# A change to a kernel

A Trainium2 kernel in raw Bass for eight cores. Each change is traced through the code before it is run; then its result is given, and at the end why.

## The inputs

From the reference program:

~~~python
D_MODEL = 1024
BATCH = 8
SEQ = 4096
DEPTH = 1
GRID_W = 64
CTX_LEN = 256
FOURIER_WIDTH = D_MODEL // 2
FOURIER_GROUPS = 4
FOURIER_GROUP_DIM = FOURIER_WIDTH // FOURIER_GROUPS
LRU_WIDTH = D_MODEL
LRU_HEADS = 8
LRU_HEAD_DIM = LRU_WIDTH // LRU_HEADS
LRU_CONV_W = 4
LRU_C = 8.0
N_DIR = 2
D_FF = 2816
N_MOD = 6
RMS_EPS = 1e-6
IN_WIDTH = FOURIER_WIDTH + 2 * LRU_WIDTH + 2 * D_MODEL
def setup_inputs(seed: int = 0) -> dict:
    key = jax.random.key(seed)
    ks = jax.random.split(key, 24)
    f32 = jnp.float32
    L, D, R, F = DEPTH, D_MODEL, LRU_WIDTH, FOURIER_WIDTH
    def nrm(k, shape, scale):
        return jax.random.normal(k, shape, f32) * scale
    a_target = jax.random.uniform(ks[12], (L, N_DIR, R), f32, 0.9, 0.999)
    sig = a_target ** (1.0 / LRU_C)
    lru_lambda = jnp.log(sig) - jnp.log1p(-sig)
    return {
        "x": nrm(ks[0], (BATCH, SEQ, D), 1.0),
        "c": nrm(ks[1], (BATCH, D), 1.0),
        "ctx": nrm(ks[2], (BATCH, CTX_LEN, D), 1.0),
        "c_ctx": nrm(ks[3], (D,), 1.0),
        "mod_w": nrm(ks[4], (L, D, N_MOD * D), 0.5 * D ** -0.5),
        "mod_b": nrm(ks[5], (L, N_MOD * D), 0.02),
        "norm1_g": 1.0 + nrm(ks[6], (L, D), 0.02),
        "norm2_g": 1.0 + nrm(ks[7], (L, D), 0.02),
        "w_in": nrm(ks[8], (L, D, IN_WIDTH), D ** -0.5),
        "lru_conv_w": nrm(ks[9], (L, LRU_CONV_W, R), LRU_CONV_W ** -0.5),
        "lru_conv_b": nrm(ks[10], (L, R), 0.02),
        "lru_ga_w": nrm(ks[11], (L, N_DIR, LRU_HEADS, LRU_HEAD_DIM, LRU_HEAD_DIM), LRU_HEAD_DIM ** -0.5),
        "lru_ga_b": nrm(ks[13], (L, N_DIR, R), 0.02),
        "lru_gx_w": nrm(ks[14], (L, N_DIR, LRU_HEADS, LRU_HEAD_DIM, LRU_HEAD_DIM), LRU_HEAD_DIM ** -0.5),
        "lru_gx_b": nrm(ks[15], (L, N_DIR, R), 0.02),
        "lru_lambda": lru_lambda,
        "w_fourier": nrm(ks[16], (L, F, D), F ** -0.5),
        "w_lru_out": nrm(ks[17], (L, R, D), R ** -0.5),
        "w_o": nrm(ks[18], (L, D, D), D ** -0.5),
        "ffn_w_up": nrm(ks[19], (L, D, 2 * D_FF), D ** -0.5),
        "ffn_conv_w": nrm(ks[20], (L, 3, 3, 2 * D_FF), 1.0 / 3.0),
        "ffn_conv_b": nrm(ks[21], (L, 2 * D_FF), 0.02),
        "ffn_w_down": nrm(ks[22], (L, D_FF, D), D_FF ** -0.5),
        "final_g": 1.0 + nrm(ks[23], (D,), 0.02),
    }
~~~

## The kernel

This version passes the check below. Parts that the changes do not touch are left out, as marked.

~~~python
import itertools
import numpy as np
import ml_dtypes
import concourse.bass as bass
import concourse.mybir as mybir
from concourse.bass_utils import run_bass_kernel_spmd
AF = mybir.ActivationFunctionType
ALU = mybir.AluOpType
F32 = mybir.dt.float32
BF16 = mybir.dt.bfloat16
SB_BASE = 16640
SB_END = 229344
# ... lines 13 to 23 left out
    def wait_ge(self, sem, v):
        if v > 0 and self.passed.get(sem, 0) < v:
            self.passed[sem] = v
            self.e.wait_ge(SEM[sem], v + BASE.get(sem, 0))
# ... lines 28 to 30 left out
def inc(name, n=1):
    COUNT[name] += n
    return SEM[name], n
def build_program():
    nc = bass.Bass("TRN2", target_bir_lowering=False)
    def din(name, shape, dt=F32):
        return nc.dram_tensor(name, list(shape), dt, kind="ExternalInput").ap()
    x_d = din("x", [NTOK, D])
    ctx_d = din("ctx", [NCTX, D])
    cvec_d = din("cvec", [128, 8, 2])
    modw_d = din("mod_w", [D, 6 * D])
    modb_d = din("mod_b", [128, 48])
    n1g_d = din("n1g", [128, 8])
    n2g_d = din("n2g", [128, 8])
    fg_d = din("final_g", [1, D])
    win_d = din("w_in", [D, 4608])
    lcw_d = din("lcw", [128, 8, 4])
    lcb_d = din("lcb", [128, 8])
    ga_d = din("ga", [128, 2048])
    gx_d = din("gx", [128, 2048])
    gab_d = din("gab", [128, 2, 8])
    gxb_d = din("gxb", [128, 2, 8])
    lam_d = din("lam", [128, 2, 8])
    wf_d = din("w_f", [512, D])
    wr_d = din("w_r", [D, D])
    wo_d = din("w_o", [D, D])
    wu_d = din("w_up", [D, 2 * DFF])
    fcq_d = din("fcq", [128, 44, 64])
    fbq_d = din("fbq", [128, 44, 4])
    i32_d = din("i32", [128, 32], BF16)
    wd_d = din("w_down", [DFF, D])
    idf_d = din("identf", [128, 128])
    idb_d = din("identb", [128, 128], BF16)
    cc_d = din("cc", [128, 384], BF16)
    fk_d = din("fk", [128, 128], BF16)
    ft_d = din("ft", [128, 17, 512], BF16)
    out_d = nc.dram_tensor("out", [NTOK, D], F32, kind="ExternalOutput").ap()
    row_s = nc.dram_tensor("row_s", [2, D], F32, kind="Internal").ap()
    wf_s = nc.dram_tensor("wf_s", [4, 128, 1024], BF16, kind="Internal").ap()
    wr_s = nc.dram_tensor("wr_s", [4, 128, 2048], BF16, kind="Internal").ap()
    wo_s = nc.dram_tensor("wo_s", [4, 128, 2048], BF16, kind="Internal").ap()
    wu_s = nc.dram_tensor("wu_s", [22, 128, 2048], BF16, kind="Internal").ap()
    wd_s = nc.dram_tensor("wd_s", [2, 128, 22, 512], BF16, kind="Internal").ap()
    zf_s = nc.dram_tensor("zf_s", [NTOK, 512], BF16, kind="Internal").ap()
# ... lines 75 to 81 stand in the diff
    class Alloc:
        def __init__(self, off):
            self.off = off
        def __call__(self, name, shape, dtype):
            n = 2 if dtype == BF16 else 4
            for d in shape[1:]:
                n *= d
            off, self.off = self.off, self.off + (n + 63) // 64 * 64
            assert self.off <= SB_END, (name, self.off)
            return nc.alloc_sbuf_tensor_at(name, list(shape), dtype, offset=off)
    sb = Alloc(SB_BASE)
    identf = sb("identf", [128, 128], F32)
    identb = sb("identb", [128, 128], BF16)
    cc = sb("cc", [128, 384], BF16)
    modc = sb("modc", [128, 48, 2], F32)
    S1 = sb("S1", [128, 2, 8], F32)
    B1 = sb("B1", [128, 2, 8], F32)
    S2 = sb("S2", [128, 8], F32)
    B2 = sb("B2", [128, 8], F32)
    n1g = sb("n1g", [128, 8], F32)
    n2g = sb("n2g", [128, 8], F32)
    lcw = sb("lcw", [128, 8, 4], F32)
    lcb = sb("lcb", [128, 8], F32)
    gab = sb("gab", [128, 2, 8], F32)
    gxb = sb("gxb", [128, 2, 8], F32)
    cneg = sb("cneg", [128, 2, 8], F32)
    cnegh = sb("cnegh", [128, 2, 8], F32)
    H0 = sb("H0", [128, 2, 8], F32)
    FBQ = sb("FBQ", [128, 44, 4], F32)
    I32 = sb("I32", [128, 32], BF16)
    small = sb("small", [128, 64], F32)
    CV = sb("CV", [128, 8, 2], F32)
    SCB = sb("SCB", [128, 8, 2], BF16)
    MODB = sb("MODB", [128, 48], F32)
    GC = sb("GC", [128, 2, 8], F32)
    EPS_AP = sb("EPS_AP", [128, 1], F32)
# ... lines 118 to 126 left out
    DYN = (sb.off + 63) // 64 * 64
    HB = [Alloc(DYN + 8192 * i)(f"HB{i}", [128, 8, 512], BF16) for i in range(NB)]
    R_OFF = DYN + 65536
    al = Alloc(R_OFF)
    ZXH = al("ZXH", [128, 4100], BF16)
    late_off = al.off
    WLF = [al("WLF0", [128, 8, 128], BF16)]
    WLR = [al("WLR0", [128, 8, 128], BF16)]
    kU_off = al.off
    WLF.append(al("WLF1", [128, 8, 128], BF16))
    WLR.append(al("WLR1", [128, 8, 128], BF16))
    WLX = al("WLX", [128, 8, 128], BF16)
    WLY = al("WLY", [128, 8, 128], BF16)
    lru_off = al.off
    LU = al("LU", [128, 4096], F32)
    LUB = al("LUB", [128, 4096], BF16)
    LSET = [(al(f"LR{i}", [128, 1024], F32), al(f"LI{i}", [128, 1024], F32), al(f"LA{i}", [128, 1024], F32)) for i in range(2)]
    LDG = al("LDG", [128, 2, 4, 128], BF16)
    LCAR = al("LCAR", [128, 16], F32)
    GTL = al("GTL", [128, 4096], BF16)
    GR = [al(f"GR{i}", [128, 512], F32) for i in range(4)]
    y_off = al.off
    LH1 = al("LH1", [128, 4096], F32)
    LHB = al("LHB", [128, 1024], F32)
    LSET.append((al("LR2", [128, 1024], F32), al("LI2", [128, 1024], F32), al("LA2", [128, 1024], F32)))
    Y = Alloc(y_off)("Y", [128, 4, 4096], BF16)
    SEM.clear()
    BASE.clear()
    COUNT.clear()
    free = []
    def need(names, soft=False):
        for n in names.split():
            handle, total = free.pop() if free and not soft else (nc.alloc_semaphore(name=n), 0)
            SEM[n], BASE[n], COUNT[n] = handle, total, total
    def over(names):
# ... lines 162 to 168 stand in the diff
        with nc.Block() as block:
            if pe:
                @block.tensor
                def _(e):
                    pe(Q(e, passed["pe"]))
            if act:
                @block.scalar
                def _(e):
                    act(Q(e, passed["act"]))
            if dve:
                @block.vector
                def _(e):
                    dve(Q(e, passed["dve"]))
            if pool:
                @block.gpsimd
                def _(e):
                    pool(Q(e, passed["pool"]))
            if sp:
                @block.sync
                def _(e):
                    sp(Q(e, passed["sp"]))
    def act_norm_stats(q, i, xt, junk):
        e, sc = q.e, small[:, (2 * i) % 64:(2 * i) % 64 + 2]
        e.activation(out=junk[:], in_=xt, func=AF.Square, accum_out=sc[:, 0:1]).then_inc(*inc("n_sum"))
        q.wait_ge("n_sum", i + 1)
        e.activation(out=sc[:, 1:2], in_=sc[:, 0:1], func=AF.Sqrt, bias=EPS_AP[:, 0:1], scale=1.0 / D).then_inc(*inc("n_rms"))
    def dve_norm_scale(q, i, xt, xs):
        e, sc = q.e, small[:, (2 * i) % 64:(2 * i) % 64 + 2]
        q.wait_ge("n_rms", i + 1)
        e.reciprocal(out=sc[:, 1:2], in_=sc[:, 1:2]).then_inc(*inc("n_rcp"))
        q.wait_ge("n_rcp", i + 1)
        q.wait_ge("n_tr", 2 * (i - 1))
        e.tensor_scalar(out=xs[i % 2][:], in0=xt, scalar1=sc[:, 1:2], scalar2=None, op0=ALU.mult).then_inc(*inc("n_xs"))
    def pe_norm_transpose(q, i, xs, banks, evicted):
        e = q.e
        q.wait_ge("n_xs", i + 1)
        for half in range(2):
# ... lines 206 to 210 left out
    def act_norm_evict(q, i, scol, bcol, dst, bank):
        q.wait_ge("n_tr", 2 * i + 1)
        for kc in range(4):
            ins = q.e.activation(out=dst(kc), in_=ps[bank][:, kc * 128:(kc + 1) * 128], func=AF.Identity,
                                 bias=bcol[:, kc:kc + 1], scale=scol[:, kc:kc + 1])
        ins.then_inc(*inc("n_eva"))
    def dve_norm_evict(q, i, scol, bcol, dst, bank):
        q.wait_ge("n_tr", 2 * i + 2)
        for kc in range(4, 8):
            ins = q.e.tensor_scalar(out=dst(kc), in0=ps[bank][:, (kc - 4) * 128:(kc - 3) * 128], scalar1=scol[:, kc:kc + 1],
                                    scalar2=bcol[:, kc:kc + 1], op0=ALU.mult, op1=ALU.add)
        ins.then_inc(*inc("n_evd"))
    need("modin silu modmm modcp lamt")
# ... lines 224 to 230 left out
    al = Alloc(lru_off)
# ... lines 232 to 236 left out
    al = Alloc(lru_off + 52480 + 4096)
# ... lines 238 to 242 left out
    def sp_mod(q):
# ... lines 244 to 246 left out
        for dst, src in ((identf, idf_d), (identb, idb_d), (cc, cc_d), (n1g, n1g_d), (n2g, n2g_d), (lcw, lcw_d), (lcb, lcb_d),
                         (gab, gab_d), (gxb, gxb_d), (cneg, lam_d), (I32, i32_d), (FBQ, fbq_d)):
            e.dma_start(out=dst[:], in_=src).then_inc(*inc("consts", 16))
# ... lines 250 to 259 left out
    def act_mod(q):
# ... lines 261 to 264 left out
        e.activation(out=cneg[:], in_=cneg[:], func=AF.Exp, scale=-1.0).then_inc(*inc("lamt"))
        q.wait_ge("lamt", 1)
        e.activation(out=cneg[:], in_=cneg[:], func=AF.Ln, bias=1.0).then_inc(*inc("lamt"))
# ... lines 268 to 295 left out
    need("n_sum n_rms n_rcp n_xs n_tr n_eva n_evd a_zfmm a_zfd a_zxmm a_zx zxc0 c_mm c_ev c_u c_ub c_gmm c_tanh c_exp c_sq c_b c_bu c_h c_h0")
# ... lines 297 to 426 left out
        e.tensor_copy(out=kUB[:], in_=kU[:]).then_inc(*inc("c_ub"))
    stage(pe_a, act_a, dve_a, pool_a, sp_a)
    over("n_sum n_rms n_rcp n_xs n_tr n_eva n_evd ctx xa0 xa1 a_zfmm a_zfd a_zxmm a_zx zxc0 c_mm c_ev")
    need("f_in0 f_in1 f_in2 f_in3 f_z0 f_z1 f_z2 f_z3 f_fk f_ft z1_st0 z1_st1 z1_st2 f_s1 f_e1 f_mm f_pq f_cc f_yd f_ya")
    al = Alloc(lru_off)
# ... lines 432 to 444 left out
    al = Alloc(lru_off)
# ... lines 446 to 450 left out
    Y_V = [Y[:, g, :].rearrange("p (k r) -> p r k", r=32) for g in range(4)]
# ... lines 452 to 533 left out
    def act_f(q):
        e = q.e
        for d in range(2):
            q.wait_ge("c_h0", d)
            for h in range(8):
                b_r, b_i, cs_ = context_gate(h)
                q.wait_ge("c_gmm", 2 * d + h // 4 + 1)
                e.activation(out=kR[:, h, :], in_=ps[b_r][:, cs_], func=AF.Tanh, bias=gab[:, d, h:h + 1], scale=0.5).then_inc(*inc("c_tanh"))
                e.activation(out=kI[:, h, :], in_=ps[b_i][:, cs_], func=AF.Tanh, bias=gxb[:, d, h:h + 1], scale=0.5).then_inc(*inc("c_tanh"))
            q.wait_ge("c_tanh", 16 * (d + 1))
            for h in range(8):
                e.activation(out=context_decay(d, h), in_=kR[:, h, :], func=AF.Exp, bias=cnegh[:, d, h:h + 1], scale=cnegh[:, d, h:h + 1]).then_inc(*inc("c_exp"))
            q.wait_ge("c_exp", 16 * d + 8)
            for h in range(8):
                e.activation(out=kR[:, h, :], in_=kR[:, h, :], func=AF.Exp, bias=cneg[:, d, h:h + 1], scale=cneg[:, d, h:h + 1]).then_inc(*inc("c_exp"))
            q.wait_ge("c_exp", 16 * d + 16)
            e.activation(out=kR[:], in_=kR[:], func=AF.Sqrt, bias=QUARTER[:, 0:1], scale=-0.25).then_inc(*inc("c_sq"))
        def mirror(ev):
# ... lines 552 to 556 left out
            dst = Y_V[g][:, 32 - k1 - k + 1:32 - k1 + 1, :][:, ::-1, ::-1]
            e.activation(out=dst, in_=src, func=AF.Copy, scale=YSCALE).then_inc(*inc("f_ya"))
# ... lines 559 to 566 left out
    def dve_f(q):
# ... lines 568 to 593 left out
        for ev in range(NEV):
# ... lines 595 to 599 left out
            dst = Y_V[g][:, k1:units[u][-1] + 1:16 if u == 0 else 1, :]
            e.tensor_scalar(out=dst, in0=src, scalar1=YSCALE, scalar2=None, op0=ALU.mult).then_inc(*inc("f_yd"))
# ... lines 602 to 614 left out
    need("y_st row_st l_gc gst0 gst1 gst2 gst3 rst0 rst1 rst2 rst3 "
# ... lines 616 to 635 left out
        for kind in kinds.split():
# ... lines 637 to 651 left out
        for kind, head, k, u in unit_list[w]:
# ... lines 653 to 711 left out
        for unit in unit_list[-1]:
# ... lines 713 to 725 left out
    def act_l(q):
        e = q.e
        def tanh_step(n):
            g = n // 2
            h, di, d, oi, hf = segment(g)
            r_, i_, a_ = LSET[g % 3]
# ... lines 732 to 737 left out
            e.activation(out=r_[:, ts_], in_=ps[b][:], func=AF.Tanh, bias=gab[:, d, h:h + 1], scale=0.5).then_inc(*inc("l_tanh"))
            q.wait_ge("l_gmm", 2 * n + 2)
            e.activation(out=i_[:, ts_], in_=ps[b + 1][:], func=AF.Tanh, bias=gxb[:, d, h:h + 1], scale=0.5).then_inc(*inc("l_tanh"))
        def decay(g):
            h, di, d, oi, hf = segment(g)
            r_, i_, a_ = LSET[g % 3]
            q.wait_ge("l_tanh", 4 * g + 4)
            e.activation(out=a_[:], in_=r_[:], func=AF.Exp, bias=cnegh[:, d, h:h + 1], scale=cnegh[:, d, h:h + 1]).then_inc(*inc("l_exp"))
        def root(g):
            r_ = LSET[g % 3][0]
            q.wait_ge("l_aa", g + 1)
            e.activation(out=r_[:], in_=r_[:], func=AF.Sqrt, bias=QUARTER[:, 0:1], scale=-0.25).then_inc(*inc("l_sq"))
        def gate(kind, head, k, u):
# ... lines 751 to 753 left out
            e.activation(out=GR[n % 4][:], in_=ps[4 + u % 4][:], func=AF.Tanh, scale=0.5).then_inc(*inc("l_eva"))
# ... lines 755 to 782 left out
    def dve_l(q):
# ... lines 784 to 806 left out
        def square(g):
            r_, i_, a_ = LSET[g % 3]
            q.wait_ge("l_exp", g + 1)
            e.tensor_tensor(out=r_[:], in0=a_[:], in1=a_[:], op=ALU.mult).then_inc(*inc("l_aa"))
        def drive(g):
            h, di, d, oi, hf = segment(g)
            r_, i_, a_ = LSET[g % 3]
            q.wait_ge("l_sq", g + 1)
            e.scalar_tensor_tensor(out=i_[:], in0=i_[:], scalar=1.0, in1=r_[:], op0=ALU.add, op1=ALU.mult).then_inc(*inc("l_b"))
# ... lines 816 to 818 left out
            e.tensor_tensor(out=i_[:], in0=i_[:], in1=LU[:, hf * TH:(hf + 1) * TH], op=ALU.mult).then_inc(*inc("l_bu"))
        def scan(g):
            h, di, d, oi, hf = segment(g)
            r_, i_, a_ = LSET[g % 3]
# ... lines 823 to 841 left out
            if d == 0:
                ins = e.tensor_tensor_scan(out=out, data0=a_[:], data1=i_[:], initial=init, op0=ALU.mult, op1=ALU.add)
            else:
                ins = e.tensor_tensor_scan(out=out[:, ::-1], data0=a_[:, ::-1], data1=i_[:, ::-1], initial=init, op0=ALU.mult, op1=ALU.add)
# ... lines 846 to 856 left out
        for unit in unit_list[-1]:
# ... lines 858 to 973 left out
                    evicted(q, kind, head, k)
                    e.dma_start(out=gate_s[k, head][:, 0 if kind == "gf" else 1, :], in_=GR[n % 4][:]).then_inc(*inc(f"gst{n % 4}", 16))
            if p == 0 and h > 0:
                result(h - 1, 2)
                result(h - 1, 3)
            if w == 30:
                q.wait_ge("l_gc", 2)
                for i in range(2):
                    e.dma_start(out=row_s[i].rearrange("(j p) -> p j", p=128), in_=GC[:, i, :], allow_slow_non_contiguous=True).then_inc(*inc("row_st", 16))
            if p == 3:
                result(h, 0)
                result(h, 1)
        result(7, 2)
        result(7, 3)
        for i in range(4):
            q.wait_ge(f"gst{i}", 16 * 32)
            q.wait_ge(f"rst{i}", 16 * 8)
        q.wait_ge("row_st", 32)
    stage(pe_l, act_l, dve_l, pool_l, sp_l)
    over("y_st row_st l_gc gst0 gst1 gst2 gst3 rst0 rst1 rst2 rst3 "
         "l_dg l_unit l_eva l_evd l_ub l_gmm l_tanh l_exp l_aa l_sq l_b l_bu l_h l_car l_hs l_ro")
    need("rows_in wf_in wr_in0 wr_in1 wr_in2 wr_in3 wo_in yb0 yb1 rb0 rb1 gg0 gg1 gg2 gg3 xq0 xq1 xq2 xq3 xq4 xq5 "
         "b_mm b_gt b_mg b_omm b_og b_x1 b_sum b_rms b_rcp b_xs b_tr b_ev")
    al = Alloc(DYN)
    H2 = al("H2", [128, 8, 2112], BF16)
    h2_end = al.off
    WF = al("WF", [128, 4, 4, 256], BF16)
    WR = al("WR", [128, 4, 8, 256], BF16)
    WO = al("WO", [128, 8, 1024], BF16)
    YB = [al(f"YB{i}", [128, 4, 512], BF16) for i in range(2)]
    RB = [al(f"RB{i}", [128, 8, 512], BF16) for i in range(2)]
    GG = [al(f"GG{i}", [128, 2, 512], F32) for i in range(4)]
    XQ = [al(f"XQ{i}", [128, D], F32) for i in range(6)]
    MG = [Alloc(ga_off)("MG0", [128, 8, 512], BF16), al("MG1", [128, 8, 512], BF16)]
    GT = [al(f"GT{i}", [128, 512], F32) for i in range(2)]
# ... lines 1009 to 1015 stand in the diff
    def b_scratch(n):
        return small[:, (2 * n) % 64:(2 * n) % 64 + 2]
    def sp_b(q):
        e = q.e
        def rows_y(blk):
            if blk >= 2:
                q.wait_ge("b_mm", 16 * (blk - 1))
            e.dma_start(out=YB[blk % 2][:], in_=y_s[blk]).then_inc(*inc(f"yb{blk % 2}", 16))
        def rows_r(blk):
            if blk >= 2:
                q.wait_ge("b_mm", 16 * (blk - 1))
            e.dma_start(out=RB[blk % 2][:], in_=r_s.rearrange("h p (b c) -> b p h c", c=512)[blk]).then_inc(*inc(f"rb{blk % 2}", 16))
        def gates(t):
            if t >= 4:
                q.wait_ge("b_mg", t - 3)
            e.dma_start(out=GG[t % 4][:], in_=gate_s[t // 8, t % 8]).then_inc(*inc(f"gg{t % 4}", 16))
        def tokens(n):
            if n >= 6:
                q.wait_ge(f"x1st{n % 6}", 64 * (n // 6))
                q.wait_ge("b_xs", n - 5)
            e.dma_start(out=XQ[n % 6][:], in_=x_q[n]).then_inc(*inc(f"xq{n % 6}", 16))
        q.wait_ge("cv_w3", 192)
        rows_y(0)
        gates(0)
        rows_r(0)
        for t in range(1, 4):
            gates(t)
        for dst, src in ((G1ROW, row_s[0:1]), (G2ROW, row_s[1:2]), (FGROW, fg_d)):
            e.dma_start(out=dst[:], in_=src.broadcast_to([128, D])).then_inc(*inc("rows_in", 16))
        e.dma_start(out=WO[:].rearrange("p (m f) c -> p m (f c)", m=4), in_=wo_s.rearrange("m p f -> p m f")).then_inc(*inc("wo_in", 16))
        for t in range(NSTEP):
            if t + 4 < NSTEP:
                gates(t + 4)
            if t % 8 == 2 and t // 8 + 1 < NB:
                rows_y(t // 8 + 1)
# ... lines 1051 to 1053 left out
    def pe_b(q):
        e = q.e
        q.wait_ge("wf_in", 16)
        for t in range(NSTEP + 10):
# ... lines 1058 to 1074 left out
                ob, j, hc = o // 8, (o % 8) // 2, o % 2
                q.wait_ge("wo_in", 16)
                q.wait_ge("b_mg", 8 * ob + 8)
                q.wait_ge("b_og", o - 1)
                for kc in range(8):
                    ins = e.matmul(ps[4 + hc][:], lhsT=MG[ob % 2][:, kc, j * 128:(j + 1) * 128], rhs=WO[:, kc, hc * 512:(hc + 1) * 512],
                                   start=kc == 0, stop=kc == 7)
                ins.then_inc(*inc("b_omm"))
            if t >= 11 and t % 2 == 1:
                n = (t - 11) // 2
                q.wait_ge("b_xs", n + 1)
                for half in range(2):
                    q.wait_ge("b_ev", 2 * (n - 1) + half + 1)
                    for c in range(4):
                        kc = half * 4 + c
                        ins = e.transpose(ps[6 + half][:, c * 128:(c + 1) * 128], XSB[n % 2][:, kc * 128:(kc + 1) * 128], identf[:])
                    ins.then_inc(*inc("b_tr"))
    def act_b(q):
        e = q.e
        def stats(n):
            sc = b_scratch(n)
            q.wait_ge("b_x1", 2 * n + 2)
            e.activation(out=JUNKB[:], in_=XQ[n % 6][:], func=AF.Square, accum_out=sc[:, 0:1]).then_inc(*inc("b_sum"))
            q.wait_ge("b_sum", n + 1)
            e.activation(out=sc[:, 1:2], in_=sc[:, 0:1], func=AF.Sqrt, bias=EPS_AP[:, 0:1], scale=1.0 / D).then_inc(*inc("b_rms"))
        def rows(n):
            for half in range(2):
                q.wait_ge("b_tr", 2 * n + half + 1)
                if n >= 24 and half == 0:
                    q.wait_ge(f"hst{n // 4 % 2}", 64)
                for c in range(4):
                    kc = half * 4 + c
                    src = ps[6 + half][:, c * 128:(c + 1) * 128]
                    pairs = src.rearrange("p (r j c) -> p r c j", r=2, c=2)
                    sc, bc = S2[:, kc:kc + 1], B2[:, kc:kc + 1]
                    if n < 16:
# ... lines 1111 to 1118 stand in the diff
                ins.then_inc(*inc("b_ev"))
        e.dma_start(out=WF[:].rearrange("p m kc c -> p m (kc c)"), in_=wf_s.rearrange("m p f -> p m f")).then_inc(*inc("wf_in", 16))
        for m in range(4):
            e.dma_start(out=WR[:, m].rearrange("p kc c -> p (kc c)"), in_=wr_s[m]).then_inc(*inc(f"wr_in{m}", 16))
        for n in range(32):
            stats(n)
            if n > 0:
                rows(n - 1)
        rows(31)
    def dve_b(q):
        e = q.e
        for t in range(NSTEP + 10):
            blk, m = t // 8, t % 8
            if t < NSTEP:
                gg = GG[t % 4]
                q.wait_ge(f"gg{t % 4}", 16 * (t // 4 + 1))
                for x in range(2):
                    q.wait_ge("b_mm", 2 * t + x + 1)
                    e.scalar_tensor_tensor(out=gg[:, x, :], in0=gg[:, x, :], scalar=1.0, in1=ps[2 * (t % 2) + x][:], op0=ALU.add,
                                           op1=ALU.mult).then_inc(*inc("b_gt"))
                q.wait_ge("b_gt", 2 * t + 2)
                if blk >= 2:
                    q.wait_ge("b_omm", 8 * (blk - 1))
                e.tensor_tensor(out=MG[blk % 2][:, m, :], in0=gg[:, 0, :], in1=gg[:, 1, :], op=ALU.add).then_inc(*inc("b_mg"))
            if 8 <= t < NSTEP + 8:
                o = t - 8
                n, hc = o // 2, o % 2
                hs = slice(hc * 512, (hc + 1) * 512)
                q.wait_ge("rows_in", 48)
                q.wait_ge("b_omm", o + 1)
                q.wait_ge("b_x1", o - 1)
                e.tensor_tensor(out=GT[hc][:], in0=ps[4 + hc][:], in1=G1ROW[:, hs], op=ALU.mult).then_inc(*inc("b_og"))
                q.wait_ge(f"xq{n % 6}", 16 * (n // 6 + 1))
                q.wait_ge("b_og", o + 1)
                e.tensor_tensor(out=XQ[n % 6][:, hs], in0=XQ[n % 6][:, hs], in1=GT[hc][:], op=ALU.add).then_inc(*inc("b_x1"))
            if t >= 10 and t % 2 == 0:
                n = (t - 10) // 2
                sc = b_scratch(n)
                q.wait_ge("b_rms", n + 1)
                e.reciprocal(out=sc[:, 1:2], in_=sc[:, 1:2]).then_inc(*inc("b_rcp"))
                q.wait_ge("b_rcp", n + 1)
                q.wait_ge("b_tr", 2 * (n - 1))
                e.tensor_scalar(out=XSB[n % 2][:], in0=XQ[n % 6][:], scalar1=sc[:, 1:2], scalar2=None, op0=ALU.mult).then_inc(*inc("b_xs"))
    def pool_b(q):
        e = q.e
        def store(n):
            q.wait_ge("b_x1", 2 * n + 2)
            for rp in range(2):
                for cp in range(2):
                    e.dma_start(out=x1_q[n, rp, cp], in_=XQ[n % 6][64 * rp + cp:64 * rp + 64:2, :]).then_inc(*inc(f"x1st{n % 6}", 64 // 4))
        def later_rows(blk):
            q.wait_ge("b_ev", 2 * (4 * blk + 4))
            for p in range(4):
                c0 = 512 * p + 128 * (blk - 4)
# ... lines 1173 to 1181 stand in the diff
        for i in range(6):
# ... lines 1183 to 1195 stand in the diff
    al = Alloc(h2_end)
    FCQ = al("FCQ", [128, 44, 64], BF16)
    PB = al("PB", [128, 22, 2048], BF16)
    U = al("U", [128, 2, 4, PL], BF16)
    RG = [al(f"rgn{i}", [128, 2048], BF16) for i in range(RGP)]
    WUP = [t[:].rearrange("p (kc c) -> p kc c", c=256) for t in RG]
    dn_off = al.off
    UT = [al(f"UT{i}", [128, 2, 4, PL], BF16) for i in range(2)]
    P = [al(f"P{i}", [128, 4, 512], BF16) for i in range(2)]
    GTG = [al(f"GTG{i}", [128, 512], F32) for i in range(2)]
    dn_end = al.off
    al = Alloc(dn_off)
    XR = [al(f"XR{i}", [128, D], F32) for i in range(5)]
    JUNKN = al("JUNKN", [128, D], BF16)
    DT = [al(f"DT{i}", [128, 512], F32) for i in range(2)]
    WDH = [al("wdh0", [128, 4, 512], BF16)]
    al = Alloc(g_off)
    WDH += [al(f"wdh{i}", [128, 4, 512], BF16) for i in range(1, 4)]
    WDP = [t[:].rearrange("p (kc c) -> p kc c", c=512) for t in RG] + WDH
    SOUT = small
    def x1_rows(half, n):
        q_, iq = n // 4, n % 4
        return q_ * 1024 + (16 * half + 4 * iq) * 32
# ... lines 1219 to 1226 stand in the diff
                q.wait_ge("u_act", use // 2 + 1)
            else:
                q.wait_ge("u_dve", (use + 1) // 2)
    def u_evict(q, s, k, copy):
        half = s // 22
        use = u_use(s, k)
# ... lines 1233 to 1248 stand in the diff
    slot_fills, slot_user = [0] * 8, [None] * 8
    def place(key, slot, used):
        slot_fills[slot] += 1
        panel_at[key] = (slot, 16 * slot_fills[slot])
        panel_after[key] = slot_user[slot]
# ... lines 1254 to 1260 stand in the diff
    def sp_g(q):
        e = q.e
        def up_panel(half, cp, wi):
            slot, _ = panel_at["up", half, cp, wi]
            after = panel_after["up", half, cp, wi]
            if after:
                q.wait_ge(*after)
            if half == 0:
                q.wait_ge("cv_wu", 352)
            e.dma_start(out=RG[slot][:], in_=wu_s[wi * 11 + cp]).then_inc(*inc(f"w{slot}", 16))
        def down_panel(half, u, g):
            nc_ = min(4, 22 - 4 * g)
            slot, _ = panel_at["down", half, u, g]
            after = panel_after["down", half, u, g]
            if after:
                q.wait_ge(*after)
            if slot >= 4:
                q.wait_ge("v_mm", 176 * (half + 1))
                q.wait_ge("v_p", 88 * (half + 1))
# ... lines 1280 to 1293 stand in the diff
            if c == 0:
                q.wait_ge("d_mm", 176 * (s // 22))
            for g in range(4):
                for p in range(4):
                    e.dma_start(out=PB[32 * g:32 * g + 32, c, 512 * p:512 * p + 512], in_=P[s % 2][32 * p:32 * p + 32, g, :]).then_inc(*inc(f"p_dma{s % 2}", 16))
        for half in range(2):
            for wi in range(2):
                up_panel(half, 0, wi)
            for c in range(22):
                s = 22 * half + c
# ... lines 1304 to 1326 stand in the diff
                if half == 1 and use < u_use(22, 4):
                    q.wait_ge("d_og", 4 * 7)
                if s == 22:
                    q.wait_ge("h2_in", 128)
                for wi in ((k // 4,) if k < 8 else (0, 1)):
                    slot, full = panel_at["up", half, c // 2, wi]
                    q.wait_ge(f"w{slot}", full)
                    w = WUP[slot]
                    for kc in range(8):
                        if k < 8:
                            o, rhs = ps[use % 4][:], H2[:, kc, (k % 4) * 512:(k % 4) * 512 + 512]
                        else:
                            o, rhs = ps[use % 4][:, 64 * wi:64 * wi + 64], H2[:, kc, 2048:2112]
                        ins = e.matmul(o, lhsT=w[:, kc, (c % 2) * 128:(c % 2) * 128 + 128], rhs=rhs, start=kc == 0, stop=kc == 7)
                ins.then_inc(*inc("u_mm"))
        def conv(s):
            half = s // 22
            q.wait_ge("u_dma", 256 * (s + 1))
            if s == 22:
                q.wait_ge("d_og", 4 * 8)
            for g in range(4):
                for wi in range(2):
# ... lines 1349 to 1355 stand in the diff
                        ins = e.matmul(ps[4 + 2 * (g % 2) + wi][:].rearrange("p (i j) -> p i j", j=32),
                                       lhsT=DG[(2 * s + wi) % 3][:, m0:m0 + 4, :].rearrange("p o c -> p (o c)"),
                                       rhs=ut[:, a:a + 16, b:b + 32], start=nb == 0, stop=nb == 3)
                    ins.then_inc(*inc("v_mm"))
        def down(half, u):
# ... lines 1361 to 1367 stand in the diff
                if u == 0 and c == 21:
                    q.wait_ge("p_dma1", 256 * 11 * (half + 1))
                elif u == 0 and c == 1:
                    q.wait_ge("p_dma1", 256 * (11 * (half + 1) - 1))
                slot, full = panel_at["down", half, u, c // 4]
                q.wait_ge(f"w{slot}", full)
                for j in range(4):
                    t = 4 * tg + j
                    ins = e.matmul(ps[down_banks(u)[j]][:], lhsT=PB[:, c, t * 128:(t + 1) * 128], rhs=WDP[slot][:, c % 4, :], start=c == 0, stop=c == 21)
                ins.then_inc(*inc("d_mm"))
        for half in range(2):
            for c in range(22):
                up(22 * half + c)
                if c > 0:
                    conv(22 * half + c - 1)
            conv(22 * half + 21)
            for u in range(8):
                down(half, u)
    def out_tile(half, j):
        return 16 * half + j
    def down_over(q):
        q.wait_ge("o_out", 16)
        for i in range(5):
            q.wait_ge(f"os{i}", 64 * len([t for t in range(16) if t % 5 == i]))
    def act_g(q):
        e = q.e
        def copy(dst, src):
            return e.activation(out=dst, in_=src, func=AF.Copy)
        def ends(half, u):
            for j in range(4):
                t = out_tile(half, 4 * (u // 2) + j)
                sc = SOUT[:, 32 + (2 * t) % 32:32 + (2 * t) % 32 + 2]
                q.wait_ge("d_x1", 4 * (8 * half + u) + j + 1)
                q.wait_ge("o_out", t - 8)
                e.activation(out=JUNKN[:], in_=XR[t % 5][:], func=AF.Square, accum_out=sc[:, 0:1]).then_inc(*inc("o_sum"))
                q.wait_ge("o_sum", t + 1)
                e.activation(out=sc[:, 1:2], in_=sc[:, 0:1], func=AF.Sqrt, bias=EPS_AP[:, 0:1], scale=1.0 / D).then_inc(*inc("o_rms"))
        for half in range(2):
# ... lines 1406 to 1412 stand in the diff
                    s -= 1
                    for g in range(4):
                        n = 4 * s + g
                        q.wait_ge("v_mm", 2 * n + 1)
                        q.wait_ge("v_p", n - 1)
                        if s == 22:
                            down_over(q)
                        e.activation(out=GTG[n % 2][:], in_=ps[4 + 2 * (g % 2)][:], func=AF.Gelu_apprx_tanh, bias=FBQ[:, s % 22, g:g + 1]).then_inc(*inc("v_gelu"))
            if half == 0:
                for u in range(2, 8, 2):
                    ends(half, u - 1)
                ends(half, 7)
            else:
                for u in range(1, 8, 2):
                    ends(half, u)
    def dve_g(q):
        e = q.e
        def copy(dst, src):
            return e.tensor_copy(out=dst, in_=src)
        def residual(half, u):
            hc = u % 2
            hs = slice(hc * 512, (hc + 1) * 512)
            for j in range(4):
                o = 4 * (8 * half + u) + j
                t = out_tile(half, 4 * (u // 2) + j)
                q.wait_ge("d_mm", 22 * (8 * half + u) + 22)
                q.wait_ge("d_x1", o - 1)
                e.tensor_tensor(out=DT[o % 2][:], in0=ps[down_banks(u)[j]][:], in1=G2ROW[:, hs], op=ALU.mult).then_inc(*inc("d_og"))
                q.wait_ge("d_og", o + 1)
                q.wait_ge(f"xr{t % 5}", 16 * (t // 5 + 1))
                e.tensor_tensor(out=XR[t % 5][:, hs], in0=XR[t % 5][:, hs], in1=DT[o % 2][:], op=ALU.add).then_inc(*inc("d_x1"))
        def ends(half, u):
            for j in range(4):
                t = out_tile(half, 4 * (u // 2) + j)
                rc = SOUT[:, 32 + (2 * t) % 32 + 1:32 + (2 * t) % 32 + 2]
                q.wait_ge("o_rms", t + 1)
                e.reciprocal(out=rc, in_=rc).then_inc(*inc("o_rcp"))
                q.wait_ge("o_rcp", t + 1)
                e.scalar_tensor_tensor(out=XR[t % 5][:], in0=XR[t % 5][:], scalar=rc, in1=FGROW[:], op0=ALU.mult, op1=ALU.mult).then_inc(*inc("o_out"))
        for half in range(2):
# ... lines 1453 to 1459 stand in the diff
                    s -= 1
                    for g in range(4):
                        n = 4 * s + g
                        q.wait_ge("v_mm", 2 * n + 2)
                        q.wait_ge("v_gelu", n + 1)
                        if s == 22:
                            down_over(q)
                        if s >= 2:
                            q.wait_ge(f"p_dma{s % 2}", 256 * (s // 2))
                        e.scalar_tensor_tensor(out=P[s % 2][:, g, :], in0=ps[5 + 2 * (g % 2)][:], scalar=FBQ[:, 22 + s % 22, g:g + 1], in1=GTG[n % 2][:],
                                               op0=ALU.add, op1=ALU.mult).then_inc(*inc("v_p"))
            for u in range(8):
                if u > 0:
                    residual(half, u - 1)
                if u >= 2 and u % 2 == 0:
                    ends(half, u - 1)
            residual(half, 7)
            ends(half, 7)
    def pool_g(q):
        e = q.e
        e.dma_start(out=FCQ[:], in_=fcq_d).then_inc(*inc("taps", 16))
        e.memset(U[:], 0.0).then_inc(*inc("u_pad"))
        q.wait_ge("taps", 16)
        def diag(s, wi):
            d = 2 * s + wi
            q.wait_ge("v_mm", 8 * ((d - 3) // 2) + (7 if d % 2 == 1 else 8))
            e.tensor_tensor(out=DG[d % 3][:], in0=I32[:].unsqueeze(1).broadcast_to([128, 64, 32]),
                            in1=FCQ[:, 2 * (s % 22) + wi, :].unsqueeze(2).broadcast_to([128, 64, 32]), op=ALU.mult).then_inc(*inc("v_dg"))
        def residual_in(half, j):
            t = out_tile(half, j)
            if t >= 5:
                q.wait_ge(f"os{t % 5}", 64 * (t // 5))
            r0 = x1_rows(half, j)
            e.dma_start(out=XR[t % 5][:], in_=x1_s[r0:r0 + 128, :]).then_inc(*inc(f"xr{t % 5}", 16))
        def result(half, j):
            t = out_tile(half, j)
            ch, iq = j // 4, j % 4
            q.wait_ge("o_out", t + 1)
            for i in range(4):
                e.dma_start(out=out_v[ch // 2, ch % 2, 16 * half + 4 * iq + i], in_=XR[t % 5][32 * i:32 * i + 32, :]).then_inc(*inc(f"os{t % 5}", 16))
        for half in range(2):
            for c in range(22):
# ... lines 1502 to 1504 left out
                for wi in range(2):
                    diag(s, wi)
                if s == 21:
                    q.wait_ge("u_dma", 256 * 22)
                    e.memset(U[:, :, 2:4, 33 * 16:33 * 17], 0.0).then_inc(*inc("u_pad"))
            q.wait_ge("v_mm", 8 * 22 * (half + 1))
            q.wait_ge("v_p", 4 * 22 * (half + 1))
# ... lines 1512 to 1541 left out
    C, S = np.cos(ang), np.sin(ang)
# ... lines 1543 to 1550 left out
def _patch_taps(w):
    w = w.reshape(3, 3, 2, 22, 4, 32)
    t = np.zeros((2, 2, 32, 22, 2, 4, 2, 2, 2, 2), np.float32)
    for pr, pc, a, b, ro, co in itertools.product(range(2), repeat=6):
        dr, dc = 2 * a - 1 + pr - ro, 2 * b - 1 + pc - co
        if abs(dr) <= 1 and abs(dc) <= 1:
            t[pr, pc, :, :, :, :, a, b, ro, co] = w[dr + 1, dc + 1].transpose(3, 1, 0, 2)
# ... lines 1558 to 1604 left out
~~~

## The check

Each version is built for the chip and then run in the instruction-level simulator with its race detector on. The run must end, and the outputs must be finite and agree with the reference within bounds. A version can fail by a data race, a semaphore race, a deadlock, NaN or inf, wrong values, a read of memory that it has not written, or a refusal by the build. The simulator fills memory that was never written with NaN and refuses most reads of bytes that still belong to an earlier tile.

## Change 1, to the kernel above

~~~diff
--- before.py
+++ after.py
@@ -75,7 +75,8 @@
     y_s = nc.dram_tensor("y_s", [8, 128, 4, 512], BF16, kind="Internal").ap()
     gate_s = nc.dram_tensor("gate_s", [8, 8, 128, 2, 512], F32, kind="Internal").ap()
     r_s = nc.dram_tensor("r_s", [8, 128, 4096], BF16, kind="Internal").ap()
-    h2_s = nc.dram_tensor("h2_s", [128, 8, 2112], BF16, kind="Internal").ap()
+    keep_s = nc.dram_tensor("keep_s", [22, 128, 2, 2, 32], BF16, kind="Internal").ap()
+    h2_s = nc.dram_tensor("h2_s", [128, 8, 2048], BF16, kind="Internal").ap()
     z1_s = nc.dram_tensor("z1_s", [32, 128, 512], BF16, kind="Internal").ap()
     x1_s = nc.dram_tensor("x1_s", [NTOK, D], F32, kind="Internal").ap()
     ps = [nc.alloc_psum_tensor(f"ps{i}", [128, 512], F32) for i in range(8)]
@@ -162,7 +163,7 @@
         for n in names.split():
             free.append((SEM[n], COUNT[n]))
     need("mw0 mw1 wax waf mwl wlx wly wlf0 wlf1 wlr0 wlr1 gates cv_w3 cv_wu cv_wd taps "
-         "x1st0 x1st1 x1st2 x1st3 x1st4 x1st5 hst0 hst1 hal xr0 xr1 xr2 xr3 xr4 os0 os1 os2 os3 os4", soft=True)
+         "x1st0 x1st1 x1st2 x1st3 x1st4 x1st5 hst0 hst1 xr0 xr1 xr2 xr3 xr4 os0 os1 os2 os3 os4", soft=True)
     need("consts zxpad ctx xa0 xa1 zf_st0 zf_st1 zf_st2")
     passed = {k: {} for k in ("pe", "act", "dve", "pool", "sp")}
     def stage(pe=None, act=None, dve=None, pool=None, sp=None):
@@ -1009,7 +1010,6 @@
     XSB = [al(f"XSB{i}", [128, D], F32) for i in range(2)]
     JUNKB = al("JUNKB", [128, D], BF16)
     HST = [al(f"HST{i}", [128, 8, 4, 128], BF16) for i in range(2)]
-    HAL = al("HAL", [128, 8, 64], BF16)
     x_q = x_d.rearrange("(q p) d -> q p d", p=128)
     x1_q = x1_s.rearrange("(rp cp i j) d -> i rp cp j d", rp=2, cp=2, i=32)
     NSTEP = 8 * NB
@@ -1111,8 +1111,6 @@
                         dst = H2[:, kc, 0:2048].rearrange("p (r c i j) -> p i r c j", r=2, c=2, i=16)[:, n]
                     else:
                         dst = HST[n // 4 % 2][:, kc].rearrange("p (r c) (i j) -> p i r c j", r=2, i=4)[:, n % 4]
-                    if n == 15:
-                        e.activation(out=HAL[:, kc, :].rearrange("p (c j) -> p c j", c=2), in_=pairs[:, 1], func=AF.Identity, bias=bc, scale=sc)
                     if n == 16:
                         e.activation(out=H2[:, kc, 2048:2112].rearrange("p (c j) -> p c j", c=2), in_=pairs[:, 0], func=AF.Identity, bias=bc, scale=sc)
                     ins = e.activation(out=dst, in_=pairs, func=AF.Identity, bias=bc, scale=sc)
@@ -1173,9 +1171,6 @@
                 e.dma_start(out=h2_s[:, :, c0:c0 + 128], in_=HST[blk % 2][:, :, p, :]).then_inc(*inc(f"hst{blk % 2}", 16))
         for n in range(32):
             store(n)
-            if n == 18:
-                q.wait_ge("b_ev", 32)
-                e.dma_start(out=h2_s[:, :, 2048:2112], in_=HAL[:]).then_inc(*inc("hal", 16))
             if n >= 21 and n % 4 == 1:
                 later_rows(n // 4 - 1)
         later_rows(7)
@@ -1183,13 +1178,12 @@
             q.wait_ge(f"x1st{i}", 64 * len(range(i, 32, 6)))
         for i in range(2):
             q.wait_ge(f"hst{i}", 128)
-        q.wait_ge("hal", 16)
     stage(pe_b, act_b, dve_b, pool_b, sp_b)
     over("rows_in wf_in wr_in0 wr_in1 wr_in2 wr_in3 wo_in yb0 yb1 rb0 rb1 gg0 gg1 gg2 gg3 xq0 xq1 xq2 xq3 xq4 xq5 "
          "b_mm b_gt b_mg b_omm b_og b_x1 b_sum b_rms b_rcp b_xs b_tr b_ev")
-    PL = 17 * 33
+    PL = 17 * 33 + 1
     RGP = 4
-    need("h2_in w0 w1 w2 w3 w4 w5 w6 w7 u_pad u_mm u_act u_dve u_dma v_dg v_mm v_gelu v_p p_dma0 p_dma1 d_mm d_og d_x1 o_sum o_rms o_rcp o_out")
+    need("h2_in w0 w1 w2 w3 w4 w5 w6 w7 u_pad u_keep u_back u_mm u_act u_dve u_dma v_dg v_mm v_gelu v_p p_dma0 p_dma1 d_mm d_og d_x1 o_sum o_rms o_rcp o_out")
     al = Alloc(g_off)
     DG = [al(f"DG{i}", [128, 64, 32], BF16) for i in range(3)]
     assert al.off <= DYN
@@ -1219,8 +1213,10 @@
     out_v = out_d.rearrange("(i rp j cp) d -> rp cp i j d", rp=2, j=32, cp=2)
     def down_banks(u):
         return [4 * (u % 2) + j for j in range(4)]
+    def u_parts(s):
+        return 9 if s < 22 else 8
     def u_use(s, k):
-        return 9 * s + k
+        return 9 * s + k if s < 22 else 9 * 22 + 8 * (s - 22) + k
     def u_done(q, use):
         if use >= 0:
             if use % 2 == 0:
@@ -1233,16 +1229,15 @@
         bank = ps[use % 4]
         q.wait_ge("u_mm", use + 1)
         q.wait_ge("u_dma", 256 * s)
+        q.wait_ge("u_keep", 32 * min(s, 22))
         q.wait_ge("u_pad", 1 if half == 0 else 2)
         if k < 8:
             wi, ch = k // 4, k % 4
             rp, cp = ch // 2, ch % 2
-            dst = U[:, wi, 2 * (1 - rp) + 1 - cp, :].rearrange("p (i j) -> p i j", j=33)[:, rp:rp + 16, cp:cp + 32]
+            dst = U[:, wi, 2 * (1 - rp) + 1 - cp, 0:17 * 33].rearrange("p (i j) -> p i j", j=33)[:, rp:rp + 16, cp:cp + 32]
             return copy(dst, bank[:].rearrange("p (i j) -> p i j", j=32))
-        r = 16 if half == 0 else 0
-        pr = 1 if half == 0 else 0
         for cp in range(2):
-            dst = U[:, :, 2 * pr + 1 - cp, 33 * r + cp:33 * r + cp + 32]
+            dst = U[:, :, 3 - cp, 33 * 16 + cp:33 * 16 + cp + 32]
             ins = copy(dst, bank[:, 0:128].rearrange("p (w c j) -> p w c j", w=2, c=2)[:, :, cp, :])
         return ins
     panel_at, panel_after = {}, {}
@@ -1254,7 +1249,7 @@
         slot_user[slot] = used
     for half_ in range(2):
         for i_ in range(22):
-            place(("up", half_, i_ // 2, i_ % 2), i_ % 4, ("u_mm", u_use(22 * half_ + 2 * (i_ // 2) + 1, 8) + 1))
+            place(("up", half_, i_ // 2, i_ % 2), i_ % 4, ("u_mm", u_use(22 * half_ + 2 * (i_ // 2) + 2, 0)))
         for i_ in range(48):
             u_, g_ = i_ // 6, i_ % 6
             place(("down", half_, u_, g_), (2, 3, 0, 1, 4, 5, 6, 7)[i_ % 8], ("d_mm", 22 * (8 * half_ + u_) + 4 * g_ + min(4, 22 - 4 * g_)))
@@ -1280,14 +1275,25 @@
             q.wait_ge("cv_wd", 352)
             e.dma_start(out=WDP[slot][:, 0:nc_, :], in_=wd_s[u % 2][:, 4 * g:4 * g + nc_, :]).then_inc(*inc(f"w{slot}", 16))
         def turn_u(s):
-            for k in range(9):
+            for k in range(u_parts(s)):
                 u_done(q, u_use(s, k))
+            if s >= 22:
+                q.wait_ge("u_back", 32 * (s - 21))
             q.wait_ge("v_mm", 8 * (s - 1))
             if s == 22:
                 down_over(q)
             for g in range(4):
                 for p in range(4):
                     e.dma_start(out=UT[s % 2][32 * p:32 * p + 32, :, g, :], in_=U[32 * g:32 * g + 32, :, p, :]).then_inc(*inc("u_dma", 16))
+            if s < 22:
+                for cp in range(2):
+                    e.dma_start(out=keep_s[s][:, :, cp], in_=U[:, :, 1 - cp, 33 * 16 + cp:33 * 16 + cp + 32]).then_inc(*inc("u_keep", 16))
+        def turn_back(s):
+            q.wait_ge("u_keep", 32 * 22)
+            q.wait_ge("u_dma", 256 * s)
+            q.wait_ge("u_pad", 2)
+            for cp in range(2):
+                e.dma_start(out=U[:, :, 1 - cp, cp:cp + 32], in_=keep_s[s - 22][:, :, cp]).then_inc(*inc("u_back", 16))
         def turn_p(s):
             c = s % 22
             q.wait_ge("v_p", 4 * s + 4)
@@ -1304,23 +1310,27 @@
                 if c % 2 == 1 and c < 21:
                     for wi in range(2):
                         up_panel(half, c // 2 + 1, wi)
+                if s == 22:
+                    turn_back(s)
                 turn_u(s)
                 if c > 0:
                     turn_p(s - 1)
+                if 22 <= s < 43:
+                    turn_back(s + 1)
             for g in range(4):
                 down_panel(half, 0, g)
             turn_p(22 * half + 21)
-            q.wait_ge("u_mm", u_use(22 * half + 21, 8) + 1)
+            q.wait_ge("u_mm", u_use(22 * half + 22, 0))
             for u in range(8):
                 for g in range(4 if u == 0 else 0, 6):
                     down_panel(half, u, g)
                 if half == 0:
-                    e.dma_start(out=H2[:, u, :], in_=h2_s[:, u, :]).then_inc(*inc("h2_in", 16))
+                    e.dma_start(out=H2[:, u, 0:2048], in_=h2_s[:, u, :]).then_inc(*inc("h2_in", 16))
     def pe_g(q):
         e = q.e
         def up(s):
             half, c = s // 22, s % 22
-            for k in range(9):
+            for k in range(u_parts(s)):
                 use = u_use(s, k)
                 if use >= 4:
                     u_done(q, use - 4)
@@ -1349,7 +1359,7 @@
                     q.wait_ge("v_dg", 2 * s + wi + 1)
                     n = 4 * s + g - 2
                     q.wait_ge("v_gelu" if wi == 0 else "v_p", n + 1)
-                    ut = UT[s % 2][:, wi, g, :].rearrange("p (i j) -> p i j", j=33)
+                    ut = UT[s % 2][:, wi, g, 0:17 * 33].rearrange("p (i j) -> p i j", j=33)
                     for nb in range(4):
                         a, b = nb // 2, nb % 2
                         m0 = (g * 4 + nb) * 4
@@ -1361,7 +1371,7 @@
             tg = u // 2
             q.wait_ge("d_og", 4 * (8 * half + u - 1))
             if u == 0:
-                for k in range(9):
+                for k in range(u_parts(22 * half + 21)):
                     u_done(q, u_use(22 * half + 21, k))
                 q.wait_ge("p_dma0", 256 * 11 * (half + 1))
             for c in range(22):
@@ -1406,7 +1416,7 @@
             for c in range(23):
                 s = 22 * half + c
                 if c < 22:
-                    for k in range(9):
+                    for k in range(u_parts(s)):
                         if u_use(s, k) % 2 == 0:
                             u_evict(q, s, k, copy).then_inc(*inc("u_act"))
                 if c > 0:
@@ -1453,7 +1463,7 @@
             for c in range(23):
                 s = 22 * half + c
                 if c < 22:
-                    for k in range(9):
+                    for k in range(u_parts(s)):
                         if u_use(s, k) % 2 == 1:
                             u_evict(q, s, k, copy).then_inc(*inc("u_dve"))
                 if c > 0:
~~~

### Trace

1. The hunks, in order.
 - `keep_s` [22,128,2,2,32] is added in DRAM and `h2_s` shrinks to 2048 columns.
 - Semaphore `hal` and tile `HAL` go, with the `n == 15` activation, the pool DMA and its waits.
 - `PL` becomes 562. `u_keep` and `u_back` are added.
 - `u_parts` gives 9 or 8, `u_use` is rebased for half 1, and `u_evict` gets a `u_keep` wait and a halo for half 0 only.
 - `place` uses `u_use(.. + 2, 0)`.
 - `turn_u` stores keeps and waits on `u_back`. `turn_back` is new.
 - The H2 reload covers 0:2048. Loops over `range(9)` use `u_parts`.

2. Geometry of the saved row. An evict with rp=1 writes plane `2 * (1 - rp) + 1 - cp` = 1-cp, rows 1..16, columns cp..cp+31. The last image row of half 0 (i=15, rp=1) therefore sits at elements 33*16+cp onward of plane 1-cp. The keep DMA reads `U[:, :, 1 - cp, 33 * 16 + cp:33 * 16 + cp + 32]`, which is exactly that row.
 The removed half-1 halo used r=0, pr=0, so it wrote plane 1-cp at elements cp..cp+31. `turn_back` writes `U[:, :, 1 - cp, cp:cp + 32]`. Plane and columns agree.
 The value is the same too: `HAL` held `pairs[:, 1]` at n=15, the very row that half 0 projects with the same weight panels.

3. Shapes. `keep_s[s][:, :, cp]` is [128,2,32], and the U slice is [128,2,32] with a unit last step. Partitions come from dim 0 on the SBUF side. bf16 starts fall on multiples of 2 bytes, which the Trainium skill's SBUF page accepts for element alignment.

4. `PL` = 562. U occupies 2*4*562*2 = 8992 bytes, which pads to 9024; with 561 it was 8976, also 9024. UT is the same size, so no later offset moves.
 Does the extra column 561 get read unwritten? The turn DMA copies full rows of 562, but `e.memset(U[:], 0.0)` writes all of U, and every evict waits for `u_pad` ≥ 1 first. The two rearranges by 33 now take `0:17*33` = 561 = 17*33, so they divide. The memset of rows 33*16:33*17 stays inside the plane.

5. Use numbering. Half 0 runs 0..197. s=22 starts at 198, and s=43 ends at 198+168+7 = 373, so `u_mm` reaches 374. ACT evicts even uses and DVE odd ones, in order; `u_done(198)` waits for `u_act` 100, the hundredth even use. This holds because `u_use` stays contiguous across the change of width.
 `place`: the half-0 pair i_=0 gives u_use(2,0)=18, both tiles finished. i_=20 gives u_use(22,0)=198. In half 1 the last gives u_use(44,0)=374, which is reached. The SP waits of 198 and 374 before the second block of down panels match.
 Banks `use % 4` start half 1 at 2,3,0,1 for uses 198..201, which are just those under `use < u_use(22, 4)` = 202 with the `d_og` wait. PE also waits on `use - 4` at every step.

6. Can an evict overwrite U while a keep is reading? Evict s waits `u_keep` ≥ 32*min(s,22). Trip s=0 waits nothing, s=1 waits 32, s=21 waits 672, and s≥22 waits 704. Each `turn_u` of half 0 adds two times 16. Could keep(s) increments fill the wait meant for keep(s-1)? keep(s) is issued only after `u_done` of tile s, whose evicts passed that same wait. The DMA page warns about two DMAs in flight on one semaphore; here only the pair of one s is in flight, and the wait asks for the full total.

7. The pool memset at s=21 waits `u_dma` 5632, not `u_keep`, so it may run beside keep(21). It writes planes 2:4 and the keep reads planes 1 and 0. Elements 528..559 of plane 1 end before plane 2 starts, so the bytes are disjoint.

8. `turn_back(22)` waits `u_keep` 704, hence all `keep_s` writes have landed before the read; the same SP queue alone would give no order. It waits `u_dma` 5632, so no turn DMA is still reading row 0, and `u_pad` 2, so the initial memset is past as well.
 Middle trip: after `turn_u(30)`, `turn_back(31)` waits `u_dma` 256*31 = 7936, the total through s=30. The last is `turn_back(43)`, called at s=42. `u_back` totals 22*32 = 704.
 `turn_u(s)` waits 32*(s-21): 32 at 22, 704 at 43. At each point exactly that many have been issued, so only the right increments meet it.

9. `turn_back(s+1)` runs beside the evicts of s+1. Do they meet? Row 0 of plane 0 (cp=1) spans bytes 2..65 and the evict starts at element 34, byte 68. In plane 1 (cp=0) it is 0..63 against 66. Planes 2 and 3 are not touched by it. With 1124-byte planes no 4-byte word is shared either. Order between them is not needed; `turn_u` waits for both.

10. Bottom row in half 1: planes 3-cp, row 16, must be zero. The last halo copy is at s=21, the memset follows `u_dma` 5632, and half-1 evicts wait `u_pad` 2 and write rows 0..15 there. It stays zero through s=43. In half 0, row 0 of planes 0 and 1 stays zero since `turn_back` starts at 22.

11. Deadlock. `turn_back(22)` needs the memset, which needs only `u_dma` of half 0. Lines 1502 to 1504 of the pool loop are left out, but the memset stands before the half-end waits. `turn_back(s+1)` needs `u_dma` from DMAs that SP has already issued. It follows `turn_p(s-1)`, which needs v_p of tile s-1: PE reaches conv(s-1) after up(s), whose evicts need only u_dma through s-1. Evicts never wait on `u_back`, so no cycle arises.

12. Removed `HAL`. No printed reader of `hal` remains, and `h2_s` columns reach at most 1536+384+128 = 2048. `later_rows` has its own `b_ev` wait, and `b_ev` is incremented by `ins`, still the dst activation. H2 2048:2112 is read only for k=8 in half 0, so the shorter reload leaves nothing stale in use. The reload is still gated by `u_mm` 198, and `h2_in` still gets 8*16 = 128.

13. Weighing. No fault was found. The riskiest new access is the `turn_back` DMA write into U beside running evicts and after earlier turns; it is closed by `q.wait_ge("u_dma", 256 * s)`, the disjoint rows, and the `u_back` wait in `turn_u`. The forecast is a pass, with the remaining doubt in the lines left out.

Verdict before the run: it passes the check (chance of passing: 91 in 100).

### Result

The version passed the check. It also gave the right result on a Trainium2 chip.

## Why change 1 passed

A near version failed with a data race:

~~~text
RaceCondition: Single-core race (core 0)
WRITE(U_13055) without proper synchronization with prior op WRITE(U_13055) that updates c_exp to 688, but this WRITE only waited on c_exp >= 672. The prior op is SDMA packets on HWDGE queue of SP (qSPDynamicHW) engines 0,1,2,3,4,5,6,7,8,9,10,11,12,13,14,15 (#1163 on engine 0).
The two writes touch different bytes of one aligned 4-byte SBUF block, which the hardware read-modify-writes as a unit.
[cut]
~~~

From that version to this one (the hunks that bear on the fault; 3 others are left out):

~~~diff
--- before.py
+++ after.py
@@ -1182,5 +1182,5 @@
     over("rows_in wf_in wr_in0 wr_in1 wr_in2 wr_in3 wo_in yb0 yb1 rb0 rb1 gg0 gg1 gg2 gg3 xq0 xq1 xq2 xq3 xq4 xq5 "
          "b_mm b_gt b_mg b_omm b_og b_x1 b_sum b_rms b_rcp b_xs b_tr b_ev")
-    PL = 17 * 33
+    PL = 17 * 33 + 1
     RGP = 4
     need("h2_in w0 w1 w2 w3 w4 w5 w6 w7 u_pad u_keep u_back u_mm u_act u_dve u_dma v_dg v_mm v_gelu v_p p_dma0 p_dma1 d_mm d_og d_x1 o_sum o_rms o_rcp o_out")
@@ -1287,12 +1287,12 @@
                     e.dma_start(out=UT[s % 2][32 * p:32 * p + 32, :, g, :], in_=U[32 * g:32 * g + 32, :, p, :]).then_inc(*inc("u_dma", 16))
             if s < 22:
-                for wi in range(2):
-                    e.dma_start(out=keep_s[s][:, wi].rearrange("p (r j) -> p r j", r=2), in_=U[:, wi, 0:2, 33 * 16:33 * 17]).then_inc(*inc("u_keep", 16))
+                for cp in range(2):
+                    e.dma_start(out=keep_s[s][:, :, cp], in_=U[:, :, 1 - cp, 33 * 16 + cp:33 * 16 + cp + 32]).then_inc(*inc("u_keep", 16))
         def turn_back(s):
             q.wait_ge("u_keep", 32 * 22)
             q.wait_ge("u_dma", 256 * s)
             q.wait_ge("u_pad", 2)
-            for wi in range(2):
-                e.dma_start(out=U[:, wi, 0:2, 0:33], in_=keep_s[s - 22][:, wi].rearrange("p (r j) -> p r j", r=2)).then_inc(*inc("u_back", 16))
+            for cp in range(2):
+                e.dma_start(out=U[:, :, 1 - cp, cp:cp + 32], in_=keep_s[s - 22][:, :, cp]).then_inc(*inc("u_back", 16))
         def turn_p(s):
             c = s % 22
~~~

The riskiest place is `turn_back(s + 1)` on SP. It writes U while ACT and DVE may evict the same tile, and nothing orders the two. They must therefore share no aligned 4-byte block. That rule comes from the message; the Trainium skill's pages do not state it.

In the near version `PL = 17 * 33`, so a plane is 1122 bytes. Plane 0's last evicted element is row 16, column 32: index 560, bytes 1120–1121. The near `turn_back` wrote `U[:, wi, 0:2, 0:33]`, whose plane 1 begins at bytes 1122–1123, in the same block 1120–1123. Planes 4 and 5 repeat this at 5608–5611. The prior op in the message must be a `turn_back` DMA, the only SP DMA that writes U; the other write must be an evict, because `turn_back` waits for both memsets of `U` through `u_pad`, and of its own DMAs the two of one tile share no block with each other, while those of different tiles write the same bytes, not different ones. `c_exp` is a reused handle: that DMA increments only `u_back`, so `u_back` is the name it carries here.

Now `PL = 17 * 33 + 1` makes planes 1124 bytes, so plane 1 starts at 1124. Padding alone would not do: a 33-wide row in plane 1 would end at byte 65, in the block 64–67 that the evict enters at 66 (not run). `U[:, :, 1 - cp, cp:cp + 32]` ends plane 1 at byte 63, and plane 0 covers 2–65 against 68. `u_back` then orders both ahead of the turn.

The trace in hindsight. The forecast was right. Step 9 decided it: it set 0–63 against 66 and 2–65 against 68, and stated that "With 1124-byte planes no 4-byte word is shared", which is exactly what the near version broke.

Step 11 is false in "whose evicts need only u_dma through s-1": `u_evict` also waits on `u_mm`, on `u_keep` for 32*min(s, 22), and on `u_pad`. None of these depends on a later tile's turn. Its "which needs only `u_dma` of half 0" is false in the same way: Pool reaches the memset behind `diag(21, 1)`, which waits for `v_mm` 167, inside `conv(20)`. That needs no later tile's turn either, so the conclusion of no cycle stands.

The counts of 198, 374, 704 and 5632 recount correctly. Step 11 noted the left-out lines of the pool loop; the passing run settles that doubt for the simulator, and the stated chip run gave the right result.

To carry over. When a DMA is allowed to write a bf16 tile beside unordered engine writes, compare the two at aligned 4-byte blocks, including where one plane's last element meets the next plane's first, and recheck after any change of plane length or row width.
